# A change to a kernel

A Trainium2 kernel in Tile for eight cores. Each change is traced through the code before it is run; then its result is given, and at the end why.

## The inputs

From the reference program:

~~~python
D_MODEL = 1024
BATCH = 1
SEQ = 512
DEPTH = 2
N_MIXERS = 2
HEAD_DIM = 64
N_MIX_HEADS = 12
N_MEM_HEADS = 4
MEM_LEN = 256
D_MIX = N_MIX_HEADS * HEAD_DIM
D_MEM = N_MEM_HEADS * HEAD_DIM
D_CAT = D_MIX + D_MEM
D_FF = -(-8 * D_MODEL // (3 * 256)) * 256
N_REL_BUCKETS = 32
REL_MAX_EXACT = 16
REL_MAX_DIST = 2048
Q_BLOCK = 128
NSA_KV_HEADS = 2
NSA_GROUP = N_MIX_HEADS // NSA_KV_HEADS
CMP_LEN = 32
CMP_STRIDE = 16
CMP_HIDDEN = 256
SEL_BLOCK = 64
N_SEL = 16
WINDOW = 512
N_BRANCH = 3
FORCE_BONUS = 1e4
NSA_IN = D_MIX + 6 * NSA_KV_HEADS * HEAD_DIM + N_MIX_HEADS * N_BRANCH + D_MEM
Q_LORA = 256
KV_LORA = 128
IDX_HEADS = 8
IDX_DIM = 64
DSA_TOPK = 256
DSA_IN = Q_LORA + KV_LORA + IDX_DIM + IDX_HEADS + D_MEM
N_NSA_LAYERS = (DEPTH + 1) // 2
N_DSA_LAYERS = DEPTH // 2
NEG = -1e30
EPS = 1e-6
kernel_name = 'hybrid_nsa_dsa_memory_trunk'
~~~

The reference program's inputs, by name, type and shape, before any split over the cores:

~~~text
x: bfloat16 [1, 512, 1024]
mem: bfloat16 [1, 256, 1024]
rel_bias: bfloat16 [32, 12]
norm_mix: bfloat16 [2, 1024]
norm_ffn: bfloat16 [2, 1024]
norm_mem: bfloat16 [2, 1024]
w_mem_kv: bfloat16 [2, 1024, 512]
w_out: bfloat16 [2, 1024, 1024]
ffn_gate: bfloat16 [2, 1024, 2816]
ffn_up: bfloat16 [2, 1024, 2816]
ffn_down: bfloat16 [2, 2816, 1024]
nsa_w_in: bfloat16 [1, 1024, 1828]
nsa_gate_b: bfloat16 [1, 36]
nsa_cmp_pos_k: bfloat16 [1, 32, 64]
nsa_cmp_pos_v: bfloat16 [1, 32, 64]
nsa_cmp_k_w1: bfloat16 [1, 2048, 256]
nsa_cmp_k_b1: bfloat16 [1, 256]
nsa_cmp_k_w2: bfloat16 [1, 256, 64]
nsa_cmp_k_b2: bfloat16 [1, 64]
nsa_cmp_v_w1: bfloat16 [1, 2048, 256]
nsa_cmp_v_b1: bfloat16 [1, 256]
nsa_cmp_v_w2: bfloat16 [1, 256, 64]
nsa_cmp_v_b2: bfloat16 [1, 64]
dsa_w_in: bfloat16 [1, 1024, 712]
dsa_q_norm: bfloat16 [1, 256]
dsa_kv_norm: bfloat16 [1, 128]
dsa_w_q_up: bfloat16 [1, 256, 768]
dsa_w_uk: bfloat16 [1, 128, 12, 64]
dsa_w_uv: bfloat16 [1, 128, 12, 64]
dsa_w_q_idx: bfloat16 [1, 256, 512]
dsa_kidx_norm: bfloat16 [1, 64]
norm_final: bfloat16 [1024]
~~~

## The kernel

This version passes the check below. Parts that the changes do not touch are left out, as marked.

~~~python
import math
import ml_dtypes
import numpy as np
import concourse.bass as bass
from concourse import mybir
F32 = mybir.dt.float32
I32 = mybir.dt.int32
F32R = mybir.dt.float32r
BF = mybir.dt.bfloat16
H16 = mybir.dt.float16
AF = mybir.ActivationFunctionType
ALU = mybir.AluOpType
# ... lines 13 to 17 left out
PITCH = 1280
# ... lines 19 to 49 left out
def kernel(tc, ins, outs):
# ... lines 51 to 56 left out
    scr = nc.dram_tensor("bias_scratch", [13, PITCH], BF, kind="Internal")
    import contextlib
    es = contextlib.ExitStack()
    with es:
# ... lines 61 to 63 left out
        def S(name, shape, dt=H16, tag=None):
            return sb.tile(shape, dt, name=name, tag=tag or name)
        def W(tag, shape, dt=H16, bufs=2):
            return wk.tile(shape, dt, name=tag, tag=tag, bufs=bufs)
        def WA(nm, shape, dt=H16):
            return wk.tile(shape, dt, name=nm, tag="WA", bufs=3)
        def WB(nm, shape, dt=H16):
# ... lines 71 to 73 left out
        def PS_():
            return P("S", 3)
# ... lines 76 to 79 left out
        def PM():
            return P("M", 1)
        es.enter_context(tc.manual_schedule())
        pid = nc.sync.partition_id()
        def after(load, ins):
            tc.add_manual_dep(load.ins, ins.ins.name, mybir.DependencyInfo(mybir.DependencyClass.Sync, mybir.DependencyReason.DATA), reason="pace loads")
# ... lines 86 to 98 left out
        for n, nm in enumerate(("norm_mix", "norm_mem", "norm_ffn", "norm_final")):
# ... lines 100 to 103 left out
        def load_norm(eng, n, nm):
            src = ins[nm].rearrange("l (k p) -> (l k) p", p=128) if n < 3 else ins[nm].rearrange("(k p) -> k p", p=128)
            eng.dma_start(out=rows[16 * n:16 * n + src.shape[0], :], in_=src)
        cst = S("cst", [128, 1056], BF)
        xo = S("xo", [64, 1024], BF)
        win = sb.tile([128, 8, 1828], BF, name="win", tag="win")
        wsrc = ins["nsa_w_in"][0].rearrange("(k p) n -> p k n", p=128)
        early = sb.tile([128, 8192], BF, name="early", tag="yrecv")
        memx = early[:, 0:2048].rearrange("p (b d) -> p b d", b=2)
# ... lines 113 to 115 left out
        gb = S("gb", [64, 36], BF)
        tie = S("tie", [64, 512], F32)
        B = S("B", [128, 2, 3, 512], BF)
        cm = S("cm", [64, 256], BF)
        pool.memset(B[:, 0, :, 256:512], NEG)
        nc.scalar.dma_start(out=cst[:], in_=cdram[:, :])
        load_norm(nc.scalar, 0, "norm_mix")
        load_norm(nc.scalar, 1, "norm_mem")
# ... lines 124 to 130 stand in the diff
        q.dma_start(out=w2[0:32, 0:64], in_=ins["nsa_cmp_k_w2"][0])
        q.dma_start(out=w2[32:64, 64:128], in_=ins["nsa_cmp_v_w2"][0])
        q.dma_start(out=rows2[36:37, 0:64], in_=ins["nsa_cmp_k_b2"][0:1, :])
        q.dma_start(out=rows2[36:37, 64:128], in_=ins["nsa_cmp_v_b2"][0:1, :])
        q.dma_start(out=rows2[37:38, 0:32], in_=ins["nsa_cmp_k_b1"][0:1, :])
        q.dma_start(out=rows2[37:38, 32:64], in_=ins["nsa_cmp_v_b1"][0:1, :])
# ... lines 137 to 158 stand in the diff
            load_norm(nc.sync, 3, "norm_final")
            nc.sync.dma_start(out=tie[32:64, :], in_=tdram[:, :])
            nc.sync.dma_start(out=cm[:], in_=bass.AP(scr, 12 * PITCH + 255, [[256, 2], [-1, 32], [1, 256]]))
        def load_wout(l):
            t = sb.tile([128, 8, 1024], BF, name="wout%d" % l, tag="wout")
            src = ins["w_out"][l].rearrange("(k p) n -> p k n", p=128)
            def piece(a):
                return lambda: nc.sync.dma_start(out=t[:, 2 * a:2 * a + 2, :], in_=src[:, 2 * a:2 * a + 2, :])
            return t, [piece(a) for a in range(4)]
        def load_ffn(l):
# ... lines 169 to 171 left out
            return (g, u, d), [
                lambda: nc.sync.dma_start(out=g[:], in_=ins["ffn_gate"][l].rearrange("(k p) n -> p k n", p=128)),
                lambda: nc.sync.dma_start(out=u[:], in_=ins["ffn_up"][l].rearrange("(k p) n -> p k n", p=128)),
                lambda: nc.sync.dma_start(out=d[:, 0:2, :], in_=ins["ffn_down"][l, 0:256, :].rearrange("(k p) n -> p k n", p=128)),
                lambda: nc.sync.dma_start(out=d[0:96, 2, :], in_=ins["ffn_down"][l, 256:352, :]),
# ... lines 177 to 181 left out
        ident = cst[:, 0:128]
# ... lines 183 to 187 left out
        sel = [cst[0:96, 128 + 128 * s:256 + 128 * s] for s in range(3)]
        rsel = cst[:, 512:544]
# ... lines 190 to 201 left out
        def warm(n, bank=PM, src=None):
            p = bank()
            for _ in range(n):
                pe.matmul(p[:], lhsT=(src or cst)[:, 0:128], rhs=(src or cst)[:, 0:512], start=True, stop=True)
        def exchange(dst, src, **kw):
            with tc.collective(replica_groups=GROUPS, shared_outs=[dst], sems=1) as cc:
                inc = cc.remote_dma_broadcast_einops(dst, src, remote_sem=cc.sems[0], **kw)
                cc.wait_inc(cc.sems[0], inc, acquire=[dst])
        def exchanges(parts):
            with tc.collective(replica_groups=GROUPS, shared_outs=[p[0] for p in parts], sems=len(parts)) as cc:
                incs = []
                for n, (dst, src, kw, produce) in enumerate(parts):
                    produce()
                    incs.append(cc.remote_dma_broadcast_einops(dst, src, remote_sem=cc.sems[n], **kw))
                for n, (dst, src, kw, produce) in enumerate(parts):
                    cc.wait_inc(cc.sems[n], incs[n], acquire=[dst])
        def bc(ap2, n):
            return ap2.unsqueeze(2).to_broadcast([ap2.shape[0], ap2.shape[1], n])
        def newton_steps(y, v):
            n = y.shape[-1]
            parts = y.shape[0]
            c = -0.703952253
            a = W("nw_a", [128, 128], F32, bufs=3)[0:parts, 0:n]
            dve.tensor_scalar(y.bitcast(I32), v.bitcast(I32), -0.5, float(0x5F1FFFF9), op0=ALU.mult, op1=ALU.add)
# ... lines 226 to 230 left out
            dve.scalar_tensor_tensor(y, in0=a, scalar=-2.38924456, in1=y, op0=ALU.add, op1=ALU.mult)
            yield
            dve.tensor_tensor(a, y, y, op=ALU.mult)
            yield
            dve.scalar_tensor_tensor(a, in0=a, scalar=-0.5 * c ** 3, in1=v, op0=ALU.mult, op1=ALU.mult)
            yield
            dve.scalar_tensor_tensor(y, in0=a, scalar=1.5 * c, in1=y, op0=ALU.add, op1=ALU.mult)
# ... lines 238 to 250 stand in the diff
                        if next(f[1], fillers) is fillers:
                            fillers.remove(f)
                rnd += 1
        def rstd_of(ss_ap, n, dim, parts=128):
            t = W("rs_t", [128, 64], F32)
            dve.tensor_scalar(t[0:parts, 0:n], ss_ap, 1.0 / dim, EPS, op0=ALU.mult, op1=ALU.add)
# ... lines 257 to 259 left out
        def norm_begin(gkey, bank):
            return {"g": nidx[gkey], "sq": WA("sq", [128, 8, 64], F32R), "hg": WB("hg", [128, 8, 64], F32), "p": bank()}
        def norm_part(nm, h_sb, c0, c1):
            act.activation(nm["sq"][:, c0:c1], h_sb[:, c0:c1], AF.Square)
            pool.tensor_tensor(nm["hg"][:, c0:c1], h_sb[:, c0:c1], bc(vecs[:, nm["g"] + c0:nm["g"] + c1], 64), op=ALU.mult)
            for k in range(c0, c1):
                pe.matmul(nm["p"][:, 0:64], lhsT=ones_r[:], rhs=nm["sq"][:, k, :], start=(k == 0), stop=(k == 7))
        def norm_rstd(nm):
            r = rstd_of(nm["p"][:, 0:64], 64, 1024)
            return lambda n: r[:].unsqueeze(1).to_broadcast([128, n, 64])
        def split(src, hi, lo, scale=1.0):
            act.mul(hi, src, scale)
            if len(src.shape) == 4:
                for h in range(src.shape[1]):
                    dve.scalar_tensor_tensor(lo[:, h], in0=src[:, h], scalar=scale, in1=hi[:, h], op0=ALU.mult, op1=ALU.subtract)
            else:
                dve.scalar_tensor_tensor(lo, in0=src, scalar=scale, in1=hi, op0=ALU.mult, op1=ALU.subtract)
# ... lines 277 to 280 left out
        rk = rmem[:, :, 0:256].bitcast(H16)
        rv0 = rmem[:, :, 256:384]
        rv1 = rmem[:, :, 384:448].bitcast(H16)
        def mem_stats():
            ss = W0["ss"] = W("mss", [128, 2], F32)
            junk = early[:, 7168:8192]
            for b in range(2):
                act.activation(junk, memx[:, b, :], AF.Square, accum_out=ss[:, b:b + 1])
        def g_mem_scale():
            ss = W0["ss"]
            t = W("mrs_t", [128, 2], F32)
            dve.tensor_scalar(t[:], ss[:], 1.0 / 1024, EPS, op0=ALU.mult, op1=ALU.add)
            yield
            r = W("mrs_r", [128, 2], F32)
            yield from newton_steps(r[:], t[:])
            yield
            rb = W("mrb", [128, 2, 128], F32, bufs=1)
            for b in range(2):
                dve.tensor_scalar(rb[:, b], ones_f[:], r[:, b:b + 1], None, op0=ALU.mult)
            yield
            pr = PF()
            for b in range(2):
                pe.matmul(pr[:, 128 * b:128 * b + 128], lhsT=rb[:, b], rhs=idf[:], start=True, stop=True)
            yield
            rT = W("mrT", [64, 256], F32, bufs=1)
            act.copy(rT[:], pr[0:64, 0:256])
            W0["r"], W0["rT"] = r, rT
        def g_mem_T():
            wg32 = early[:, 5120:7168].bitcast(F32).rearrange("p (l k n) -> p l k n", l=2, k=8)
            wgh = W0["wgh"] = W("wgh", [128, 2, 8, 64], H16, bufs=1)
            wgl = W0["wgl"] = W("wgl", [128, 8, 64], H16, bufs=1)
            for b in range(2):
                for k4 in range(2):
                    p = PF()
                    for k in range(4):
                        kk = 4 * k4 + k
                        pe.matmul(p[:, 128 * k:128 * k + 128], lhsT=memx[:, b, 128 * kk:128 * kk + 128], rhs=ident, start=True, stop=True)
                    yield
                    (act.copy if k4 else dve.tensor_copy)(memT[:, 4 * k4:4 * k4 + 4, 128 * b:128 * b + 128], p[:].rearrange("p (k m) -> p k m", k=4))
                    yield
                l = b
                o = nidx[("norm_mem", l)]
                pool.tensor_tensor(wg32[:, l], wmem[:, l], bc(vecs[:, o:o + 8], 64), op=ALU.mult)
                yield
                act.copy(wgh[:, l], wg32[:, l])
                if l == 0:
                    pool.tensor_tensor(wgl[:], wg32[:, 0], wgh[:, 0], op=ALU.subtract)
                yield
        def g_memory():
            snd = W("msnd", [128, 448], F32, bufs=1)
            sk = snd[:, 0:256].bitcast(H16).rearrange("p (l m) -> p l m", l=2)
            sv0 = snd[:, 256:384].rearrange("p (b d) -> p b d", b=2)
            sv1 = snd[:, 384:448].bitcast(H16).rearrange("p (b d) -> p b d", b=2)
            pool.memset(sk[64:128, 1, :], 0.0)
            wgh, wgl, r, rT = W0["wgh"], W0["wgl"], W0["r"], W0["rT"]
            for l in range(2):
                ws = [wgh[:, l], wgl[:]][0:2 - l]
                n = 8 * len(ws)
                p = PF()
                i = 0
                for w in ws:
                    for k in range(8):
                        pe.matmul(p[0:64, 0:256], lhsT=w[:, k, :], rhs=memT[:, k, :], start=(i == 0), stop=(i == n - 1))
                        i += 1
                    yield
                if l == 0:
                    k32 = W("k32", [64, 256], F32, bufs=1)
                    dve.tensor_tensor(k32[:], p[0:64, 0:256], rT[0:64, :], op=ALU.mult)
                    yield
                    act.copy(sk[0:64, 0, :], k32[:])
                    yield
                    dve.tensor_tensor(sk[64:128, 0, :], k32[:], sk[0:64, 0, :], op=ALU.subtract)
                else:
                    dve.tensor_tensor(sk[0:64, 1, :], p[0:64, 0:256], rT[0:64, :], op=ALU.mult)
                p = PF()
                for b in range(2):
                    i = 0
                    for w in ws:
                        for k in range(8):
                            pe.matmul(p[:, 64 * b:64 * b + 64], lhsT=memT[:, k, 128 * b:128 * b + 128], rhs=w[:, k, :], start=(i == 0), stop=(i == n - 1))
                            i += 1
                    yield
                sv = sv0 if l == 0 else sv1
                dve.tensor_tensor(sv, p[:, 0:128].rearrange("p (b d) -> p b d", b=2), bc(r[:, 0:2], 64), op=ALU.mult)
                yield
            exchange(rmem[:], snd[:], repeat="R p f -> S p R f")
            W0["mem"] = True
# ... lines 368 to 374 left out
        def mem_attend(l, qm, OT, rk, rv):
            p = PF()
            for hm in range(4):
                st = 64 * (hm % 2)
                t = hm // 2
                pe.matmul(p[st:st + 64, 256 * t:256 * t + 256], lhsT=qm[:, hm, :], rhs=rk[0:64, hm, 256:512], start=True, stop=True)
# ... lines 381 to 384 left out
            Pm = WB("mP", [128, 2, 256], H16)
# ... lines 386 to 389 left out
            ds = []
            for t in range(2):
                d = W("diag", [128, 128], H16, bufs=4)
                dve.tensor_scalar(d[:], id16[:], rc[:, t:t + 1], None, op0=ALU.mult)
                ds.append(d)
            yield
            pt = PT()
            for t in range(2):
                for b in range(2):
                    d = ds[t]
                    pe.matmul(pt[:, 128 * (2 * t + b):128 * (2 * t + b) + 128], lhsT=Pm[:, t, 128 * b:128 * b + 128], rhs=d[:], start=True, stop=True)
            PT16 = WB("mPT", [128, 2, 2, 128], H16)
            act.copy(PT16[:], pt[:].rearrange("p (t b r) -> p t b r", t=2, b=2))
            po = PM()
            for hm in range(4):
                st = 64 * (hm % 2)
                t = hm // 2
# ... lines 407 to 425 stand in the diff
        ffn_gates = []
        YP = ((0, 4), (4, 6), (6, 8))
        def ffn(l, hT, wts, nm):
            wg, wu, wd = wts
            np_ = 2 if l == 0 else 1
            hs = [W("hn", [128, 8, 64], H16) for _ in range(np_)]
            ev = sb.tile([128, 8192], H16, name="ev%d" % l, tag="ev")
            warm(17 - 3 * l)
            rb = norm_rstd(nm)
            hg = nm["hg"]
            def hi(kh):
                cs = slice(4 * kh, 4 * kh + 4)
                return lambda: dve.tensor_tensor(hs[0][:, cs], hg[:, cs], rb(4), op=ALU.mult)
            def lo():
                dve.tensor_tensor(hg[:], hg[:], rb(8), op=ALU.mult)
                dve.tensor_tensor(hs[1][:], hg[:], hs[0][:], op=ALU.subtract)
# ... lines 442 to 444 left out
            if l == 0:
                evl = ev[:, 4096:8192].rearrange("p (r k i) -> p r k i", r=8, k=8)
                parts.append((evl.rearrange("p r k i -> p r (k i)"), hs[1][:].rearrange("p k i -> p (k i)"), ag, lo))
            exchanges(parts)
            srcs = [[evp[0][:, :, k, :] for k in range(4)], [evp[1][:, :, k, :] for k in range(4)]]
            if l == 0:
                srcs.append([evl[:, :, k, :] for k in range(8)])
            acts = [sb.tile([128, 3, 512], H16, name="act%d_%d" % (l, i), tag="actT%d" % i) for i in range(np_)]
            ms = [128, 128, 96]
            pgs = [[PS_(), PS_()], [PS_(), PF()], [PT(), PT()]]
            for i, src in enumerate(srcs):
                for t in range(3):
                    m = ms[t]
                    for w, p in ((wg, pgs[t][0]), (wu, pgs[t][1])):
                        for kk, x in enumerate(src):
                            k = 4 * i + kk if i < 2 else kk
                            mm = pe.matmul(p[0:m, :], lhsT=w[:, k, 128 * t:128 * t + m], rhs=x, start=(i == 0 and kk == 0), stop=(i == len(srcs) - 1 and k == 7))
                            if i == len(srcs) - 1 and t == 0 and kk == 0 and w is wg:
                                ffn_gates.append(mm)
            for t in range(3):
# ... lines 465 to 468 left out
                gs = WB("gs", [128, 512], F32)
# ... lines 470 to 494 left out
            def down(n):
                a0, b0 = YP[n]
                def go():
                    dps = [f() for f in banks[n]]
                    for tt in ((0, 1), (2,)):
                        for c in range(b0 - a0):
                            cc = a0 + c
# ... lines 502 to 506 left out
                            if t == 2:
                                src = p[:].rearrange("p (r i) -> p r i", r=8)
# ... lines 509 to 530 left out
        warm(4, src=wtile)
# ... lines 532 to 538 left out
        hT = S("hT", [128, 8, 64], F32)
# ... lines 540 to 550 left out
        dve.tensor_tensor(xl[:], hg[:], xn[:], op=ALU.subtract)
        warm(2)
# ... lines 553 to 555 left out
        warm(6)
        rs0 = rstd_of(p2[:, 0:64], 64, 1024)
        def rbc(n):
            return rs0[:].unsqueeze(1).to_broadcast([128, n, 64])
        def proj(p_ap, c0, m):
            i = 0
            for xx in (xn, xl):
                for k in range(8):
                    last = pe.matmul(p_ap, lhsT=win[:, k, c0:c0 + m], rhs=xx[:, k, :], start=(i == 0), stop=(i == 15))
                    i += 1
            return last
        snd = W("snd", [128, 384], F32, bufs=1)
        kvs = snd[:, 0:256].bitcast(H16).rearrange("p (n i) -> p n i", n=8)
        pack = sb.tile([128, 4096], F32, name="pack", tag="ev")
        pk8 = pack[:, 0:3072].rearrange("p (r f) -> p r f", r=8)
        kvr = pk8[:, :, 0:256].bitcast(H16).rearrange("p r (n i) -> p r n i", n=8)
# ... lines 572 to 578 stand in the diff
            lastv = proj(pv[:, 64 * br:64 * br + 64], 1152 + 256 * br, 128)
        dve.tensor_copy(hT[:], px)
        kr = W("kr", [128, 4, 64], F32, bufs=1)
        kt16 = W("kt16", [128, 4, 64], H16, bufs=1)
        dve.tensor_tensor(kr[:], pk[:, 0:256].rearrange("p (n i) -> p n i", n=4), rbc(4), op=ALU.mult)
        act.copy(kt16[:], kr[:])
        dve.tensor_tensor(snd[:, 256:384].rearrange("p (n i) -> p n i", n=2), pv[:, 0:128].rearrange("p (n i) -> p n i", n=2), rbc(2), op=ALU.mult)
        for g in range(2):
            gs = slice(64 * g, 64 * g + 64)
            act.copy(kvs[0:64, g:4:2, :], kt16[gs, 0:2])
            dve.tensor_tensor(kvs[64:128, g:4:2, :], kr[gs, 0:2], kt16[gs, 0:2], op=ALU.subtract)
# ... lines 590 to 598 stand in the diff
        Qm2 = S("Qm2", [128, 4, 64])
        pq = PS_()
# ... lines 601 to 618 stand in the diff
        gl = W("gl", [64, 36], F32)
        gates = S("gates", [128, 2, 3, 3], F32)
        def g_gates():
            pr = PF()
            pe.matmul(pr[0:64, 0:1], lhsT=rs0[0:1, :], rhs=ones_f[0:1, 0:1], start=True, stop=True)
            i = 0
            for xx in (xn, xl):
                for k in range(8):
                    pe.matmul(pr[0:64, 64:100], lhsT=xx[:, k, :], rhs=win[:, k, 1536:1572], start=(i == 0), stop=(i == 15))
                    i += 1
            for t in range(2):
                proj(pr[:, 128 + 64 * t:192 + 64 * t], 1572 + 128 * t, 128)
            yield
            rc = W("rc64", [64, 1], F32)
            dve.tensor_copy(rc[:], pr[0:64, 0:1])
            yield
            dve.scalar_tensor_tensor(gl[:], in0=pr[0:64, 64:100], scalar=rc[:], in1=gb[:], op0=ALU.mult, op1=ALU.add)
            qm = W("qm32", [128, 2, 64], F32, bufs=1)
            dve.scalar_tensor_tensor(qm[:], in0=pr[:, 128:256].rearrange("p (j i) -> p j i", j=2), scalar=0.125, in1=rbc(2), op0=ALU.mult, op1=ALU.mult)
            yield
            act.activation(gl[:], gl[:], AF.Tanh, scale=0.5)
            yield
            dve.tensor_scalar(gl[:], gl[:], 0.5, 0.5, op0=ALU.mult, op1=ALU.add)
            yield
            for h in range(2):
                for hh in range(4):
                    pool.tensor_copy(gates[32 * hh:32 * hh + 32, h], gl[32 * h:32 * h + 32, :].rearrange("p (t a b) -> p t a b", t=3, a=4)[:, :, hh, :])
            for e in range(2):
                st = slice(64 * e, 64 * e + 64)
                ot = slice(64 - 64 * e, 128 - 64 * e)
                act.copy(Qm1[st, e:4:2, :], qm[st])
                yield
                dve.tensor_tensor(Qm2[st, e:4:2, :], qm[st], Qm1[st, e:4:2, :], op=ALU.subtract)
                pool.tensor_copy(Qm1[ot, e:4:2, :], Qm1[st, e:4:2, :])
                pool.tensor_copy(Qm2[ot, e:4:2, :], Qm2[st, e:4:2, :])
                yield
# ... lines 655 to 662 left out
        def g_values():
            for br in range(2):
                vn = WB("vn", [128, 512], F32)
                dve.tensor_copy(vn[:].rearrange("p (h r i) -> p h r i", h=2, r=8), vr[:, :, br, :].rearrange("p r (h i) -> p h r i", h=2))
                yield
                pt = PT()
                for kb in range(4):
                    pe.transpose(pt[:, 128 * kb:128 * kb + 128], vn[:, 128 * kb:128 * kb + 128], idf[:])
                yield
                act.copy(Vt[br][:], pt[:].rearrange("p (k d) -> p k d", k=4))
                yield
        def g_compress():
            for h in range(2):
                src = kvr[:, :, 4:8, :].rearrange("p r n (g x) -> p r (n g) x", g=2)[:, :, :, 16 * h:16 * h + 16]
# ... lines 677 to 685 left out
            cs = W("cs", [128, 64], F32)
# ... lines 687 to 726 left out
        JS = [(h, T) for h in range(2) for T in range(3)]
# ... lines 728 to 735 left out
        def g_cmp():
# ... lines 737 to 747 left out
            dve.tensor_tensor(kcf[64:128], kcv[0:64, :], kcf[0:64], op=ALU.subtract)
# ... lines 749 to 752 left out
            for j, (h, T) in enumerate(JS):
                scores(pcv[:, j, 0:31], T, h, lambda g: kc[:, g, :], B[:, h, T, 31:512:16])
# ... lines 755 to 758 left out
            csub = W("csub", [128, 6, 31], F32, bufs=1)
            dve.tensor_tensor(csub[:], pcv[:, :, 0:31], bc(cmx[:], 31), op=ALU.subtract)
            yield
            Pc = W("Pc", [128, 6, 31], F32, bufs=1)
            act.activation(Pc[:], csub[:], AF.Exp)
            yield
            dve.tensor_reduce(csum[:], Pc[:], axis=AX.X, op=ALU.add)
            for a2 in range(2):
# ... lines 767 to 770 left out
                if a2 == 0:
                    dve.reciprocal(csum[:], csum[:])
                else:
                    dve.scalar_tensor_tensor(csum[:], in0=cmx[:], scalar=-1e29, in1=csum[:], op0=ALU.is_gt, op1=ALU.mult)
# ... lines 775 to 782 stand in the diff
        def g_item(j):
            h, T = JS[j]
            nk = 256 * (h + 1)
            w = 64 * len(PARTS[T])
            P32s, sms, pts = [], [], []
            for br in range(2):
                s = PS_()
# ... lines 790 to 795 stand in the diff
                P32 = WA("P32", [128, 512], F32)
                sm = W("sm", [128, 1], F32, bufs=8)
                ex = act.activation(P32[:, 0:nk], s[:, 0:nk], AF.Exp, bias=nm[:], scale=1.0, accum_out=sm[:])
                if pending:
                    after(pending.pop(0)(), ex)
                P32s.append(P32)
                sms.append(sm)
                yield
            scs = []
            for br in range(2):
                pts.append(transpose32(P32s[br], nk // 128))
                sc = W("sc", [128, 1], F32, bufs=8)
                dve.reciprocal(sc[:], sms[br][:])
                scs.append(sc)
                yield
            po = PM()
            for br in range(2):
                dve.tensor_tensor(scs[br][:], scs[br][:], gates[:, h, T, 1 + br:2 + br], op=ALU.mult)
                for kb in range(nk // 128):
                    pe.matmul(po[:, 128 * br:128 * br + w], lhsT=pts[br][:, kb, :], rhs=Vt[br][:, kb, vcols(T)], start=(kb == 0), stop=(kb == nk // 128 - 1))
            if not W0["oc"]:
                W0["late"].append(j)
            for n, (g, a0, a1) in enumerate(PARTS[T]):
                rs_ = slice(32 * a0, 32 * a1)
                if W0["oc"]:
                    dve.scalar_tensor_tensor(o32[rs_, j, :], in0=po[rs_, 64 * n:64 * n + 64], scalar=scs[0][rs_], in1=oc32[rs_, j, :], op0=ALU.mult, op1=ALU.add)
                else:
                    dve.tensor_scalar(o32[rs_, j, :], po[rs_, 64 * n:64 * n + 64], scs[0][rs_], None, op0=ALU.mult)
                dve.scalar_tensor_tensor(o32[rs_, j, :], in0=po[rs_, 128 + 64 * n:192 + 64 * n], scalar=scs[1][rs_], in1=o32[rs_, j, :], op0=ALU.mult, op1=ALU.add)
        def g_cmpout():
            po = PF()
# ... lines 827 to 844 left out
        def g_emit(js):
# ... lines 846 to 863 left out
            for j in js:
                h, T = JS[j]
# ... lines 866 to 870 left out
        def g_mem0():
            while not W0.get("mem"):
                yield
            p = PS_()
            for hm in range(4):
                st = 64 * (hm % 2)
                t = hm // 2
                for i, q in enumerate((Qm1, Qm2)):
                    pe.matmul(p[st:st + 64, 256 * t:256 * t + 256], lhsT=q[:, hm, :], rhs=rk[:, hm, 0:256], start=(i == 0), stop=(i == 1))
            nm = W("mnm", [128, 2], F32)
            dve.tensor_reduce(nm[:], p[:].rearrange("p (t m) -> p t m", t=2), axis=AX.X, op=ALU.max, negate=True)
            sm = W("msm", [128, 2], F32)
            Pm = WA("P32", [128, 512], F32)
            for t in range(2):
                act.activation(Pm[:, 256 * t:256 * t + 256], p[:, 256 * t:256 * t + 256], AF.Exp, bias=nm[:, t:t + 1], scale=1.0, accum_out=sm[:, t:t + 1])
            yield
            rc = W("mrc", [128, 2], F32)
            dve.reciprocal(rc[:], sm[:])
            PTm = transpose32(Pm, 4)
            yield
            po = PM()
            for t in range(2):
                for b in range(2):
                    pe.matmul(po[:, 128 * t:128 * t + 128], lhsT=PTm[:, 2 * t + b, :], rhs=rv0[:, 4 + 2 * t:6 + 2 * t, 64 * b:64 * b + 64], start=(b == 0), stop=(b == 1))
            o = W("o32m", [128, 2, 64], F32, bufs=1)
            for t in range(2):
                for e in range(2):
                    st = slice(64 * e, 64 * e + 64)
                    dve.tensor_scalar(o[st, t, :], po[st, 128 * t + 64 * e:128 * t + 64 * e + 64], rc[st, t:t + 1], None, op0=ALU.mult)
            yield
            oh = W("omh", [128, 2, 64], H16, bufs=1)
            olo = W("oml", [128, 2, 64], H16, bufs=1)
            dve.tensor_copy(oh[:], o[:])
            dve.tensor_tensor(olo[:], o[:], oh[:], op=ALU.subtract)
            yield
            p = PF()
            for i, oo in enumerate((oh, olo)):
                for t in range(2):
                    for e in range(2):
                        pe.matmul(p[64 * e:64 * e + 64, 128 * i + 64 * t:128 * i + 64 * t + 64], lhsT=oo[:, t, :], rhs=id16[:, 64 * e:64 * e + 64], start=True, stop=True)
            yield
            act.copy(OTh[:, 6:8, :], p[:, 0:128].rearrange("p (t i) -> p t i", t=2))
            dve.tensor_copy(OTl[:, 6:8, :], p[:, 128:256].rearrange("p (t i) -> p t i", t=2))
        def g_tail():
            yield from g_compress()
            for _ in range(7):
                yield
            yield from g_cmp()
            yield from g_cmpout()
            W0["oc"] = True
            emitted = 0
            while emitted < 6:
                if W0["done"] > emitted:
                    js = list(range(emitted, min(W0["done"], emitted + 4)))
                    emitted = js[-1] + 1
                    yield from g_emit(js)
                else:
                    yield
        W0["oc"] = False
        W0["late"] = []
        W0["done"] = 0
# ... lines 932 to 950 stand in the diff
                n1.update(norm_begin(("norm_mix", 1), PM))
            norm_part(n1, hT, a, b)
            warm(3, PF)
        yr0 = ffn(0, hT, ffn0, nmf)
        warm(4, PF)
        y_sum0(yr0, l1_norm_part)
        l1w = sb.tile([128, 9792], BF, name="l1w", tag="win")
# ... lines 958 to 962 left out
        d = nc.sync.dma_start(out=dwin, in_=ins["dsa_w_in"][0].rearrange("(k p) n -> p k n", p=128))
        after(d, ffn_gates[0])
        nc.sync.dma_start(out=wqu, in_=ins["dsa_w_q_up"][0].rearrange("(k p) n -> p k n", p=128))
        nc.sync.dma_start(out=wqi, in_=ins["dsa_w_q_idx"][0].rearrange("(k p) n -> p k n", p=128))
        nc.sync.dma_start(out=wuk, in_=ins["dsa_w_uk"][0].rearrange("r h d -> r (h d)"))
        nc.sync.dma_start(out=wuv, in_=ins["dsa_w_uv"][0].rearrange("r h d -> r (h d)"))
        wout1, pieces = load_wout(1)
        for f in pieces:
            f()
        wukT = sb.tile([64, 12, 128], H16, name="wukT", tag="PcT")
        xn1 = W("hn", [128, 8, 64], H16)
        xl1 = W("hn", [128, 8, 64], H16)
        v1 = W("rs_t", [128, 64], F32)
        dve.tensor_scalar(v1[:], n1["p"][:, 0:64], 1.0 / 1024, EPS, op0=ALU.mult, op1=ALU.add)
        y1 = W("rs_r", [128, 64], F32)
        dve.tensor_scalar(y1[:].bitcast(I32), v1[:].bitcast(I32), -0.5, float(0x5F1FFFF9), op0=ALU.mult, op1=ALU.add)
        dve.tensor_tensor(n1["hg"][:], n1["hg"][:], y1[:].unsqueeze(1).to_broadcast([128, 8, 64]), op=ALU.mult)
# ... lines 980 to 999 left out
        def proj1(p_ap, c0, c1, precise=False):
# ... lines 1001 to 1024 left out
        for a, dim, src in ((0, 128, pn[:, 0:64]), (1, 64, pn[:, 64:128])):
# ... lines 1026 to 1030 left out
        for _ in ga:
# ... lines 1032 to 1038 left out
        for _ in gb_:
# ... lines 1040 to 1061 left out
        p = PS_()
        for j in range(4):
            i = 0
            for cc in (cq, cql):
                for k in range(2):
                    pe.matmul(p[:, 64 * j:64 * j + 64], lhsT=wqi[:, k, 128 * j:128 * j + 128], rhs=cc[:, k, :], start=(i == 0), stop=(i == 3))
# ... lines 1068 to 1073 left out
        for e in range(2):
            st = slice(64 * e, 64 * e + 64)
            ot = slice(64 - 64 * e, 128 - 64 * e)
            pqi = p[st, 0:256].rearrange("p (j h i) -> p h j i", j=4, h=2)
            act.copy(QI1[st, :, e:8:2, :], pqi)
            pool.tensor_copy(QI1[ot, :, e:8:2, :], QI1[st, :, e:8:2, :])
            halves.append((st, ot, pqi))
        for e, (st, ot, pqi) in enumerate(halves):
            for h in range(2):
                dve.tensor_tensor(QI2[st, h, e:8:2, :], pqi[:, h], QI1[st, h, e:8:2, :], op=ALU.subtract)
            act.copy(QI2[ot, :, e:8:2, :], QI2[st, :, e:8:2, :])
        qm1 = W("qm", [64, 4, 64], H16)
        dve.scalar_tensor_tensor(qm1[:], in0=pm1[0:64, 0:256].rearrange("p (j i) -> p j i", j=4), scalar=0.125, in1=rho[0:64].unsqueeze(1).to_broadcast([64, 4, 64]), op0=ALU.mult, op1=ALU.mult)
        wr = W("wr", [128, 2, 2], F32)
        for h in range(2):
            for hh in range(4):
                pool.tensor_copy(wr[32 * hh:32 * hh + 32, h, :], wi[32 * h:32 * h + 32, hh:8:4])
        wsel = W("wsel", [128, 2, 2, 32], F32)
# ... lines 1092 to 1098 stand in the diff
        sco = S("sco", [96, 256], F32, tag="o32")
        kview = ckr[:, :, 1, :].rearrange("p r (h i) -> p h r i", h=2)
        rls = []
        for s in range(3):
            h = 0 if s == 0 else 1
            khalf = 1 if s == 2 else 0
            rl = WA("rl", [128, 2, 256], F32)
            pl = PS_()
            for t in range(2):
                for i, q in enumerate((QI1, QI2)):
                    pe.matmul(pl[:, 256 * t:256 * t + 256], lhsT=q[:, h, 4 * t:4 * t + 4, :], rhs=kview[:, khalf], start=(i == 0), stop=(i == 1))
            act.activation(rl[:], pl[:].rearrange("p (t n) -> p t n", t=2), AF.Relu)
            rls.append((h, rl))
        for s, (h, rl) in enumerate(rls):
# ... lines 1113 to 1115 left out
            dve.tensor_tensor(sco[32 * s:32 * s + 32, :], pr_[0:32, 0:256], scmask[:, s], op=ALU.add)
        next(ma)
        for _ in ma:
            pass
        q2 = W("q2", [64, 12, 64], H16, bufs=1)
# ... lines 1121 to 1142 left out
        order = (3, 4, 5, 0, 1, 2)
        pre = {}
        def pre_scores(j):
            h, T = JS[j]
            s = PS_()
            nk = 256 * (h + 1)
            pe.matmul(s[:, 0:nk], lhsT=qa[:, h, 4 * T:4 * T + 4, :], rhs=cn[:, 0:nk], start=True, stop=False, skip_group_check=True)
            pe.matmul(s[:, 0:nk], lhsT=ident, rhs=B[:, h, T, 0:nk], start=False, stop=False, skip_group_check=True)
            pre[j] = s
        ol = S("ol", [128, 12, 64], tag="Q2")
        for j in order[0:3]:
# ... lines 1154 to 1166 left out
        dve.tensor_tensor(mg[32:64, 127:128], lst[32:64, 127:128], l2[32:64, 127:128], op=ALU.max)
        thr = S("thr", [96, 1], F32)
        dve.tensor_copy(thr[0:32, :], lst[0:32, 127:128])
        dve.tensor_reduce(thr[32:64, :], mg[32:64, :], axis=AX.X, op=ALU.max)
# ... lines 1171 to 1181 stand in the diff
            if j not in pre:
                pre_scores(j)
            s = pre[j]
            for kh in range(h + 1):
                ks = slice(256 * kh, 256 * kh + 256)
                pe.matmul(s[:, ks], lhsT=sel[h + kh], rhs=selm[:], start=False, stop=True, skip_group_check=True)
            nm = W("nm", [128, 1], F32, bufs=4)
            dve.tensor_reduce(nm[:], s[:, 0:nk], axis=AX.X, op=ALU.max, negate=True)
            Pt = WA("Pt", [128, 512], H16)
            sm = W("sm", [128, 1], F32, bufs=8)
            act.activation(Pt[:, 0:nk], s[:, 0:nk], AF.Exp, bias=nm[:], scale=1.0, accum_out=sm[:])
            yield
            sc = W("sc", [128, 1], F32, bufs=8)
            dve.reciprocal(sc[:], sm[:])
            d = W("diag", [128, 128], H16, bufs=4)
            pool.tensor_scalar(d[:], id16[:], sc[:], None, op0=ALU.mult)
            yield
            pt = PT()
            for kb in range(nk // 128):
                pe.matmul(pt[:, 128 * kb:128 * kb + 128], lhsT=Pt[:, 128 * kb:128 * kb + 128], rhs=d[:], start=True, stop=True)
            PTt = WB("PTt", [128, 4, 128], H16)
# ... lines 1203 to 1219 stand in the diff
        nc.sync.dma_start(out=gtok, in_=ins["norm_final"].rearrange("(o n) -> o n", o=1).to_broadcast([64, 1024]))
        for ch in range(2):
            p = PT()
            for c in range(4):
                pe.transpose(p[0:64, 128 * c:128 * c + 128], hT[:, 4 * ch + c, :], idf[:])
            act.copy(htok[:, 512 * ch:512 * ch + 512], p[0:64, :])
        yr1 = ffn(1, hT, ffn1, nmf)
        ss = W("fss", [64, 4], F32)
        fin = [PT(), PT()]
        hsum = [WA("hsum", [64, 512], F32) for _ in range(2)]
        hgt = [WB("hgt", [64, 512], F32) for _ in range(2)]
        junk = WA("fjunk", [64, 512], F32)
        for n, (a, b) in enumerate(YP):
# ... lines 1233 to 1235 left out
            ch = a // 4
            cs = slice(128 * a - 512 * ch, 128 * b - 512 * ch)
            gs = slice(128 * a, 128 * b)
            dve.tensor_tensor(hsum[ch][:, cs], fin[ch][0:64, cs], htok[:, gs], op=ALU.add)
            act.activation(junk[:, cs], hsum[ch][:, cs], AF.Square, accum_out=ss[:, n:n + 1])
            pool.tensor_tensor(hgt[ch][:, cs], hsum[ch][:, cs], gtok[:, gs], op=ALU.mult)
        dve.tensor_reduce(ss[:, 3:4], ss[:, 0:3], axis=AX.X, op=ALU.add)
        r = rstd_of(ss[:, 3:4], 1, 1024, parts=64)
        os_ = [WB("os%d" % q, [64, 512], BF) if q else WA("os%d" % q, [64, 512], BF) for q in range(2)]
        orv = sb.tile([64, 2, 8, 512], BF, name="orv", tag="wout")
# ... lines 1246 to 1253 left out
~~~

## The check

Each version is built for the chip and then run in the instruction-level simulator with its race detector on. The run must end, and the outputs must be finite and agree with the reference within bounds. A version can fail by a data race, a semaphore race, a deadlock, NaN or inf, wrong values, a read of memory that it has not written, or a refusal by the build. The simulator fills memory that was never written with NaN and refuses most reads of bytes that still belong to an earlier tile. Tile gives a tile its slot at its first write; tiles of one tag take their slots in the order in which the code first writes them, while other ready work may be reordered; a deadlock over slots is found when the kernel is built.

## Change 1, to the kernel above

~~~diff
--- before.py
+++ after.py
@@ -124,7 +124,8 @@
         nc.scalar.dma_start(out=relb[:, 0:12], in_=ins["rel_bias"][:, :])
         nc.sync.dma_start(out=xo[0:32, :], in_=ins["x"][0, bass.ds(pid * 32, 32), :])
         nc.sync.dma_start(out=xo[32:64, :], in_=ins["x"][0, bass.ds(pid * 32 + 256, 32), :])
-        nc.sync.dma_start(out=win[:, :, 768:1536], in_=wsrc[:, :, 768:1536])
+        for c0 in (768, 1152):
+            nc.sync.dma_start(out=win[:, :, c0:c0 + 384], in_=wsrc[:, :, c0:c0 + 384])
         q = nc.gpsimd
         q.dma_start(out=rows2[0:16, :], in_=ins["nsa_cmp_pos_k"][0].rearrange("(m a) d -> m (a d)", a=2))
         q.dma_start(out=rows2[16:32, :], in_=ins["nsa_cmp_pos_v"][0].rearrange("(m a) d -> m (a d)", a=2))
@@ -137,22 +138,25 @@
         q.dma_start(out=rows2[32:34, :], in_=ins["dsa_q_norm"][0].rearrange("(k p) -> k p", p=128))
         q.dma_start(out=rows2[34:35, :], in_=ins["dsa_kv_norm"][0:1, :])
         q.dma_start(out=rows2[35:36, :].rearrange("p (a d) -> p a d", a=2), in_=ins["dsa_kidx_norm"][0:1, :].unsqueeze(1).to_broadcast([1, 2, 64]))
+        def load_bias(h):
+            ts = []
+            for T in range(3):
+                nk = 256 * (h + 1)
+                src = bass.AP(scr, 4 * T * PITCH + 511 - 256 * h, [[PITCH, 4], [-1, 32], [1, nk]])
+                ts.append(nc.sync.dma_start(out=B[:, h, T, 0:nk], in_=src))
+            return ts[0]
         def loads_b():
             nc.sync.dma_start(out=scr[:, bass.ds(pid * 32, 1024)], in_=gtab[:])
             nc.sync.dma_start(out=win[:, :, 0:384], in_=wsrc[:, :, 0:384])
+            nc.sync.dma_start(out=win[:, :, 384:768], in_=wsrc[:, :, 384:768])
+            load_bias(0)
+        def loads_c(gate):
+            t = nc.sync.dma_start(out=win[:, :, 1536:1828], in_=wsrc[:, :, 1536:1828])
+            after(t, gate)
+            nc.sync.dma_start(out=gb[:], in_=ins["nsa_gate_b"][0:1, :].to_broadcast([64, 36]))
             nc.sync.dma_start(out=memx, in_=ins["mem"][0].rearrange("(b p) d -> p b d", p=128))
             nc.sync.dma_start(out=wmem, in_=ins["w_mem_kv"].rearrange("l (k p) n -> p l k n", p=128))
-        def loads_c(gate):
-            t = nc.sync.dma_start(out=win[:, :, 384:768], in_=wsrc[:, :, 384:768])
-            after(t, gate)
-            for h in range(2):
-                for T in range(3):
-                    nk = 256 * (h + 1)
-                    src = bass.AP(scr, 4 * T * PITCH + 511 - 256 * h, [[PITCH, 4], [-1, 32], [1, nk]])
-                    nc.sync.dma_start(out=B[:, h, T, 0:nk], in_=src)
-                if h == 0:
-                    nc.sync.dma_start(out=win[:, :, 1536:1828], in_=wsrc[:, :, 1536:1828])
-                    nc.sync.dma_start(out=gb[:], in_=ins["nsa_gate_b"][0:1, :].to_broadcast([64, 36]))
+            load_bias(1)
             nc.sync.dma_start(out=w1[:, 0], in_=ins["nsa_cmp_k_w1"][0].rearrange("(m p) h -> p m h", p=128))
             nc.sync.dma_start(out=w1[:, 1], in_=ins["nsa_cmp_v_w1"][0].rearrange("(m p) h -> p m h", p=128))
             load_norm(nc.sync, 2, "norm_ffn")
@@ -238,13 +242,13 @@
         def rsqrt_newton(y, v):
             for _ in newton_steps(y, v):
                 pass
-        def run(tasks, fillers=()):
+        def run(tasks, fillers=(), oldest=False):
             tasks = [(a, g) for a, g in tasks]
             fillers = [(a, g) for a, g in fillers]
             rnd = 0
             while tasks or fillers:
                 live = [t for t in tasks if t[0] <= rnd]
-                for t in live[::-1] or [None]:
+                for t in (live if oldest else live[::-1]) or [None]:
                     if t and next(t[1], tasks) is tasks:
                         tasks.remove(t)
                     for f in [f for f in fillers if f[0] <= rnd]:
@@ -407,19 +411,19 @@
                 for b in range(2):
                     pe.matmul(po[st:st + 64, 64 * t:64 * t + 64], lhsT=rv[:, 4 + hm, 64 * b:64 * b + 64], rhs=PT16[:, t, b, st:st + 64], start=(b == 0), stop=(b == 1))
             act.copy(OT[:, 6:8, :], po[:, 0:128].rearrange("p (t i) -> p t i", t=2))
-        def proj_out(OTs, hT, wout, gkey):
-            p = PM()
+        def proj_out(OT, hT, wout, gkey):
             nm = norm_begin(gkey, PF)
-            n = 8 * len(OTs)
+            n = OT.shape[2] // 64
+            ps_ = [PM(), PS_()]
             for ch in range(2):
-                for c in range(4 * ch, 4 * ch + 4):
-                    i = 0
-                    for OT in OTs:
-                        for k in range(8):
-                            pe.matmul(p[:, 64 * c:64 * c + 64], lhsT=wout[:, k, 128 * c:128 * c + 128], rhs=OT[:, k, :], start=(i == 0), stop=(i == n - 1))
-                            i += 1
+                for c in range(4):
+                    cc = 4 * ch + c
+                    for k in range(8):
+                        pe.matmul(ps_[ch][:, 64 * n * c:64 * n * (c + 1)], lhsT=wout[:, k, 128 * cc:128 * cc + 128], rhs=OT[:, k, :], start=(k == 0), stop=(k == 7))
                 cs = slice(4 * ch, 4 * ch + 4)
-                dve.tensor_tensor(hT[:, cs], hT[:, cs], p[:, 256 * ch:256 * ch + 256].rearrange("p (c i) -> p c i", c=4), op=ALU.add)
+                pv_ = ps_[ch][:, 0:256 * n].rearrange("p (c a i) -> p c a i", c=4, a=n)
+                for a in range(n):
+                    dve.tensor_tensor(hT[:, cs], hT[:, cs], pv_[:, :, a, :], op=ALU.add)
             for ch in range(2):
                 norm_part(nm, hT, 4 * ch, 4 * ch + 4)
             return nm
@@ -572,7 +576,7 @@
         vr = pk8[:, :, 256:384].rearrange("p r (n i) -> p r n i", n=2)
         rawN = pack[:, 3072:4096].bitcast(H16).rearrange("p (n h r x) -> p n h r x", n=8, h=2, r=8)
         pk = PS_()
-        for n, c0 in enumerate((1024, 1280, 768, 896)):
+        for n, c0 in ((2, 768), (3, 896), (0, 1024), (1, 1280)):
             proj(pk[:, 64 * n:64 * n + 64], c0, 128)
         pv = PS_()
         for br in range(2):
@@ -590,9 +594,9 @@
             for par in range(2):
                 ds = slice(64 * par, 64 * par + 64)
                 act.copy(kvs[ds, 4:6, 32 * g:32 * g + 32], kt16[gs, 2:4, par:64:2])
-                dve.tensor_tensor(kvs[ds, 6:8, 32 * g:32 * g + 32], kr[gs, 2:4, par:64:2], kt16[gs, 2:4, par:64:2], op=ALU.subtract)
+                last_kv = dve.tensor_tensor(kvs[ds, 6:8, 32 * g:32 * g + 32], kr[gs, 2:4, par:64:2], kt16[gs, 2:4, par:64:2], op=ALU.subtract)
         exchange(pk8, snd[:], repeat="R p f -> S p R f")
-        mem_stats()
+        loads_c(last_kv)
         Q1 = S("Q1", [128, 2, 12, 32])
         Q2 = S("Q2", [128, 2, 12, 32])
         Qm1 = S("Qm1", [128, 4, 64])
@@ -601,18 +605,16 @@
         def g_q():
             q32 = WA("q32", [128, 6, 64], F32)
             for j in range(6):
-                mm = proj(pq[:, 64 * j:64 * j + 64], 128 * j, 128)
-                if j == 2:
-                    loads_c(mm)
+                proj(pq[:, 64 * j:64 * j + 64], 128 * j, 128)
                 yield
             dve.scalar_tensor_tensor(q32[:], in0=pq[:, 0:384].rearrange("p (j i) -> p j i", j=6), scalar=0.125, in1=rbc(6), op0=ALU.mult, op1=ALU.mult)
             yield
-            for e in range(2):
-                st = slice(64 * e, 64 * e + 64)
-                ot = slice(64 - 64 * e, 128 - 64 * e)
+            strips = [(slice(64 * e, 64 * e + 64), slice(64 - 64 * e, 128 - 64 * e)) for e in range(2)]
+            for e, (st, ot) in enumerate(strips):
                 act.copy(Q1[st, :, e:12:2, :], q32[st].rearrange("p j (h i) -> p h j i", h=2))
                 pool.tensor_copy(Q1[ot, :, e:12:2, :], Q1[st, :, e:12:2, :])
-                yield
+            yield
+            for e, (st, ot) in enumerate(strips):
                 for h in range(2):
                     dve.tensor_tensor(Q2[st, h, e:12:2, :], q32[st, :, 32 * h:32 * h + 32], Q1[st, h, e:12:2, :], op=ALU.subtract)
                 act.copy(Q2[ot, :, e:12:2, :], Q2[st, :, e:12:2, :])
@@ -775,8 +777,9 @@
                 act.copy(PcT[:, 3 * a2:3 * a2 + 3, :], pt[0:31, 0:384].rearrange("p (a r) -> p a r", a=3))
                 yield
             dve.tensor_tensor(csum[:], csum[:], gates[:, :, :, 0].rearrange("p h t -> p (h t)"), op=ALU.mult)
-        OTh = W("OT", [128, 8, 64])
-        OTl = W("OT", [128, 8, 64])
+        OT2 = W("OT", [128, 8, 128], bufs=1)
+        OTh = OT2[:, :, 0:64]
+        OTl = OT2[:, :, 64:128]
         wout0, pending = load_wout(0)
         ffn0, more = load_ffn(0)
         pending += more
@@ -790,6 +793,7 @@
                 def keys(g):
                     kview = kvr[:, :, 2 * br + g, :].rearrange("p r (h i) -> p h r i", h=2)
                     return kview if h == 1 else kview[:, 0]
+                pe.matmul(s[:, 0:nk], lhsT=cst[:, 0:128], rhs=cst[:, 0:nk], start=True, stop=True)
                 scores(s[:, 0:nk], T, h, keys, B[:, h, T, 0:nk])
                 nm = W("nm", [128, 1], F32, bufs=4)
                 dve.tensor_reduce(nm[:], s[:, 0:nk], axis=AX.X, op=ALU.max, negate=True)
@@ -932,19 +936,20 @@
         def g_item_(j):
             yield from g_item(j)
             W0["done"] += 1
-        gq = g_q()
-        for _ in range(3):
-            next(gq)
-        run([(0, g_mem_scale()), (0, g_mem_T())])
-        gm = g_memory()
-        next(gm)
-        next(gm)
-        run([(0, gq)])
+        def g_memall():
+            mem_stats()
+            yield
+            yield from g_mem_T()
+            yield from g_mem_scale()
+            yield from g_memory()
+        for _ in g_q():
+            pass
         gt = g_tail()
-        run([(2 * j, g_item_(j)) for j in range(6)] + [(12, g_mem0())],
-            [(0, gt), (0, g_gates()), (0, g_values()), (0, gt), (0, gm)])
+        gg = g_gates()
+        run([(2 * j, g_item_(j)) for j in range(6)] + [(9, g_mem0())],
+            [(1, gg), (5, gt), (0, g_values()), (1, gg), (5, gt), (4, g_memall())])
         load_vecs2()
-        nmf = proj_out([OTh, OTl], hT, wout0, ("norm_ffn", 0))
+        nmf = proj_out(OT2, hT, wout0, ("norm_ffn", 0))
         n1 = {}
         def l1_norm_part(a, b):
             if not n1:
@@ -1092,7 +1097,7 @@
         for h in range(2):
             for t in range(2):
                 dve.tensor_scalar(wsel[:, h, t, :], rsel, wr[:, h, t:t + 1], None, op0=ALU.mult)
-        OT1 = W("OT", [128, 8, 64], H16)
+        OT1 = W("OT", [128, 8, 128], H16, bufs=1)[:, :, 0:64]
         ma = mem_attend(1, qm1, OT1, rk, rv1)
         warm(5)
         next(ma)
@@ -1171,11 +1176,7 @@
         dve.tensor_copy(thr[64:96, :], thr[32:64, :])
         selm = S("selm", [96, 256], BF)
         dve.tensor_scalar(selm[:], sco[:], thr[:], NEG, op0=ALU.is_lt, op1=ALU.mult)
-        warm(36)
-        def g_warm1():
-            for _ in range(14):
-                warm(1)
-                yield
+        warm(30)
         def g_item1(j):
             h, T = JS[j]
             nk = 256 * (h + 1)
@@ -1203,17 +1204,18 @@
             (act.copy if T % 2 else dve.tensor_copy)(PTt[:, 0:nk // 128, :], pt[:, 0:nk].rearrange("p (k r) -> p k r", r=128))
             yield
             po = PF()
+            pe.matmul(po[:], lhsT=cst[:, 0:128], rhs=cst[:, 0:512], start=True, stop=True)
             for kb in range(nk // 128):
                 pe.matmul(po[:, 0:128], lhsT=ckv[:, kb, :], rhs=PTt[:, kb, :], start=(kb == 0), stop=(kb == nk // 128 - 1))
             act.copy(ol[:, 4 * T:4 * T + 4, 32 * h:32 * h + 32], po[:, 0:128].rearrange("p (a i) -> p a i", a=4))
-        run([(n, g_item1(j)) for n, j in enumerate(order)], [(0, g_warm1())])
+        run([(2 * (n // 3), g_item1(j)) for n, j in enumerate(order)], oldest=True)
         p = PF()
         for hd in range(12):
             st = 64 * (hd % 2)
             t = hd // 2
             pe.matmul(p[st:st + 64, 64 * t:64 * t + 64], lhsT=wuv[:, 64 * hd:64 * hd + 64], rhs=ol[:, hd, :], start=True, stop=True)
         dve.tensor_copy(OT1[:, 0:6, :], p[:, 0:384].rearrange("p (j i) -> p j i", j=6))
-        nmf = proj_out([OT1], hT, wout1, ("norm_ffn", 1))
+        nmf = proj_out(OT1, hT, wout1, ("norm_ffn", 1))
         fin_t = sb.tile([128, 1536], F32, name="fin_t", tag="B")
         htok = fin_t[0:64, 0:1024]
         gtok = fin_t[0:64, 1024:1536].bitcast(BF)
~~~

### Trace

1. The diff, hunk by hunk.
 - The `win` 768:1536 load becomes two 384-column loads.
 - `load_bias(h)` is split out. `loads_b` gains win 384:768 and bias 0. `loads_c(gate)` takes win 1536:1828, `gb`, `memx`, `wmem` and bias 1.
 - `run` gains `oldest`.
 - `proj_out` takes one OT, two PSUM tiles (tags M and S) and n column halves.
 - The order of the `pk` projections changes.
 - `loads_c(last_kv)` replaces `mem_stats()` after the exchange.
 - `g_q` loses its `loads_c` call and regroups its strips.
 - `OT2` [128,8,128] with bufs=1 replaces two OT tiles. OT1 is a slice of the same tag.
 - A dummy matmul goes into `s` in `g_item` and into `po` in `g_item1`.
 - `g_memall` moves memory work into the fillers, with new start rounds.
 - Layer 1 drops `g_warm1` and starts items in two groups of three.

2. Loads. The pieces 768:1152 and 1152:1536 tile 768:1536 exactly. With 0:384, 384:768 and 1536:1828, all 1828 columns of `win` are still written. `pk` reads 768, 896, 1024 and 1280 (128 wide) and `pv` reads 1152 and 1408. All lie inside loaded ranges.

3. Is the scratch table read before it is stored? `loads_b` issues the `scr` store first and `load_bias(0)` after it. `load_bias(1)` and the `cm` load come later in `loads_c`. The DMA page of the Trainium skill says that one queue does not order a read behind a write and that the completion semaphore must be waited on. Here both sides are traced accesses of the tensor `scr`, and only the tracked read-after-write dependency supplies that wait. `B[:, 0, :, 256:512]` is memset and `B[:, 0, T, 0:256]` is loaded, so B is filled.

4. Gate of `loads_c`. `last_kv` is bound in the g and par loops and is a DVE instruction that needs only `kr` and `kt16`. Those need win 768:1536, loaded earlier on sync. No DVE instruction up to `last_kv` depends on a load from `loads_c`, so the sync queue cannot wait on itself. `memx`, `wmem`, `w1` and `gb` are all issued in the trace before the readers in the final `run`.

5. Projection order. Each `proj` starts with start=True, which clears bits over the bank, but every group of 16 matmuls finishes before the next begins. Column slots 64*n are unchanged (768 into n=2, 896 into 3, 1024 into 0, 1280 into 1). Values are the same.

6. Are `gates` written before `g_item` reads them?
 - Item 0 yields in rounds 0 to 3 and reads `gates` in its fifth step, round 4.
 - `gg` is listed twice with start 1. Round 1 has one live task, giving steps 1 and 2. Round 2 has two live tasks, giving steps 3 to 6.
 - The `pool.tensor_copy(gates...)` lines stand after the fifth yield, so in step 6. Written in round 2, read in round 4.

7. Is `Vt` ready? `g_values` gets one step in round 0, one in round 1, two in round 2 and two in round 3. `Vt[0]` is step 3 and `Vt[1]` is step 6, at the end of round 3. Item 0 reads both in round 4, with no round to spare but in the right order.

8. Duplicate fillers. When `gg` ends, `fillers.remove(f)` drops one equal tuple and the second entry drops the other on its own turn. The inner loop walks a copied list. The same holds for `gt`.

9. Memory path. `g_memall` runs stats, transposes, scale, then `g_memory`. `W0["ss"]` is set before `g_mem_scale`; `wgh`, `wgl`, `r` and `rT` are all set before `g_memory`. `memx` is early[0:2048], `wg32` is 5120:7168 and `junk` is 7168:8192, which are disjoint. `g_mem0` starts in round 9 and spins on `W0["mem"]`; `g_memall` continues after the items end, since an idle task still steps the fillers. `Qm1` and `Qm2` are complete long before.

10. WA slots (3). In round 2 item 1 steps first and takes the third P32. In round 3 its second P32 needs item 0's first slot, whose transposes were traced in round 2. Item j against j+1 repeats this. `g_mem0` adds its tile only once the memory exchange is traced, about 35 filler steps from round 4 on, when the items are finished.

11. Could PF slots deadlock now that `g_mem_T` runs beside `g_tail`? In `g_mem_T` a tile takes four matmuls, one yield, then its copy, with no later PE write to the tile itself. `g_memory` does hold a tile over a yield with PE writes after it. It was already a filler beside `gt`. The bodies of `g_compress` and `g_cmpout` and the PF count are left out, so this stays unproved, but no printed line closes a cycle.

12. Dummy matmuls. `cst[:, 0:128]` against `cst[:, 0:nk]` is bf16 by bf16, nk at most 512 fp32, one bank, and `cst` has 1056 loaded columns. It is start and stop, so the group is closed. In `g_item1` the next matmul has start=True and overwrites the columns read. In `g_item`, the start flags of `scores` are left out. The PSUM page of the Trainium skill says bits persist from earlier matmuls, so a `scores` without its own start would already have met set bits in a recycled bank; it likely has its own start, which overwrites what the dummy wrote. PE writes land in issue order.

13. `proj_out`. For layer 0, n is 2: 64*2*4 = 512 columns fill one bank exactly; `pv_` splits as c=4, a=2, i=64 and both halves are added to `hT`. This equals wout·(OTh+OTl). For layer 1, n is 1 and 256 columns are used. Each add has one PSUM input. M and S tiles from the items have been read by then.

14. OT tag. One 2048-byte slot replaces two of 1024. OT1's first write, in `mem_attend`, comes after layer 0's `proj_out` reads, so the slot is free. `g_mem0` fills 6:8 of both halves; `g_emit`, left out, fills the rest.

15. Layer 1 grouping. Items 3, 4, 5 hold the three S slots from `pre_scores`. All three exps are traced in round 0, so items 0, 1, 2 get S slots in round 2. Three `Pt` fill WA; in round 2, oldest first, items 3 to 5 read `Pt` on PE before item 0 takes a slot. Suppose WB has two slots: the third `PTt` on ACT waits for item 3's `po`. On PE before that stand only `pt` tiles and scores of 0 to 2, whose slots are released by instructions ahead of that ACT copy. No cycle. `diag` (4) holds three, and the next three come in round 3, after the first are read.

16. Weighing. No printed line yields a fault. The riskiest new access is the read of `Vt[1]` and `gates` in round 4, closed by the step counts of 7 and 6; the remaining doubt is PF slots in left-out bodies. The forecast is a pass.

Verdict before the run: it passes the check (chance of passing: 77 in 100).

### Result

The version passed the check.

## Why change 1 passed

A near version read memory that it had not written, or went out of bounds:

~~~text
concourse.bass_interp.WorkerFailure: Worker process crashed during simulation: 1 (exit code 1), 2 (exit code 1), 3 (exit code 1), 4 (exit code 1), 5 (exit code 1), 6 (exit code 1), 7 (exit code 1), 8 (exit code 1)
Worker 1 raised RuntimeError: Attempt to read data for sbuf tensor gates_369 (id: 48) accessed memory that's uninitialized
(The other workers' errors are in this exception's `raised`, and on stderr.)
~~~

From that version to this one:

~~~diff
--- before.py
+++ after.py
@@ -152,9 +152,9 @@
             load_bias(0)
         def loads_c(gate):
-            t = nc.sync.dma_start(out=memx, in_=ins["mem"][0].rearrange("(b p) d -> p b d", p=128))
+            t = nc.sync.dma_start(out=win[:, :, 1536:1828], in_=wsrc[:, :, 1536:1828])
             after(t, gate)
+            nc.sync.dma_start(out=gb[:], in_=ins["nsa_gate_b"][0:1, :].to_broadcast([64, 36]))
+            nc.sync.dma_start(out=memx, in_=ins["mem"][0].rearrange("(b p) d -> p b d", p=128))
             nc.sync.dma_start(out=wmem, in_=ins["w_mem_kv"].rearrange("l (k p) n -> p l k n", p=128))
-            nc.sync.dma_start(out=win[:, :, 1536:1828], in_=wsrc[:, :, 1536:1828])
-            nc.sync.dma_start(out=gb[:], in_=ins["nsa_gate_b"][0:1, :].to_broadcast([64, 36]))
             load_bias(1)
             nc.sync.dma_start(out=w1[:, 0], in_=ins["nsa_cmp_k_w1"][0].rearrange("(m p) h -> p m h", p=128))
@@ -946,6 +946,7 @@
             pass
         gt = g_tail()
+        gg = g_gates()
         run([(2 * j, g_item_(j)) for j in range(6)] + [(9, g_mem0())],
-            [(4, gt), (5, g_gates()), (0, g_values()), (4, gt), (3, g_memall())])
+            [(1, gg), (5, gt), (0, g_values()), (1, gg), (5, gt), (4, g_memall())])
         load_vecs2()
         nmf = proj_out(OT2, hT, wout0, ("norm_ffn", 0))
~~~

The place most easily broken is the start round of `g_gates` as a filler. `gates` is written by `pool.tensor_copy(gates[...` after five yields, so in the sixth step. Item 0 has four yields before `scs[br]` is multiplied by `gates[:, h, T, 1 + br:2 + br]`; starting in round 0, it reads in round 4.

In `run`, each live task steps once every listed filler whose start round has come. With `(1, gg)` listed twice, round 1 has one live item and gives two steps; round 2 has two live items and gives four. The sixth step falls in round 2, two rounds before the read.

The near version listed `(5, g_gates())` once. Its first step could not come before round 5, after item 0's read had already been traced in round 4. A write traced later cannot be a dependency of that read, so nothing had filled the tile, and the simulator reported `gates_369` as accessed memory that is uninitialized. The message names the tensor, not the reading instruction; item 0's multiply is the likely reader, being the first traced.

The code gives one half of the deciding rule, that the order in which generators are stepped is the traced order; the other half, that a reader is tied only to writers traced before it, is how Tile tracks dependencies. The message confirms it.

On a chip. No chip run of this version is shown, and a pass in the simulator leaves that open.

The trace in hindsight. The forecast was right. Step 6 decided it: four yields before item 0's read in round 4, five before the write, two steps in round 1 and four in round 2; the recount agrees. Step 7's count for `Vt` also holds (steps 3 and 6, the last in round 3).

Step 15 is false in "the third `PTt` on ACT": the third of `order` is item 5, T = 2, and `act.copy if T % 2 else dve.tensor_copy` puts that copy on DVE. No cycle follows there either.

Steps 11, 12, 14 and 15 leaned on left-out bodies or assumed slot counts. The result settles the open doubt of step 11, PF slots: the build found no deadlock.

To carry over. When a change moves the start round or the number of listings of a filler generator, count its yields to the write and the reader's yields to the first read, with the live tasks per round, and check that the write is traced first.
